# A change to a kernel

A Trainium2 kernel in raw Bass. Each change is traced through the code before it is run; then its result is given, and at the end why.

## The inputs

From the reference program:

~~~python
D_MODEL = 1024
BATCH = 1
SEQ = 512
DEPTH = 1
HEAD_DIM = 64
NORM_EPS = 1e-6
RWKV_HEADS = 8
RWKV_WIDTH = RWKV_HEADS * HEAD_DIM
LORA_DECAY = 64
LORA_AAA = 64
LORA_GATE = 128
RWKV_COLS = 3 * RWKV_WIDTH + LORA_DECAY + LORA_AAA + LORA_GATE
RWKV_SPLITS = (RWKV_WIDTH, 2 * RWKV_WIDTH, 3 * RWKV_WIDTH,
               3 * RWKV_WIDTH + LORA_DECAY, 3 * RWKV_WIDTH + LORA_DECAY + LORA_AAA)
RWKV_GN_EPS = 64e-5
CONV_WIDTH = 512
CONV_K = 3
CONV_COLS = 3 * CONV_WIDTH
ATTN_GROUPS = ((128, 1), (512, 4), (2048, 16))
HEADS_PER_GROUP = 4
ATTN_HEADS = HEADS_PER_GROUP * len(ATTN_GROUPS)
ATTN_WIDTH = ATTN_HEADS * HEAD_DIM
ATTN_COLS = 3 * ATTN_WIDTH
ATTN_OUT_WIDTH = HEADS_PER_GROUP * HEAD_DIM
ALIBI_MAX_EXP = 8.0
N_BRANCH = 3
GATE_COLS = N_BRANCH * D_MODEL
IN_COLS = RWKV_COLS + CONV_COLS + ATTN_COLS + GATE_COLS
IN_SPLITS = (RWKV_COLS, RWKV_COLS + CONV_COLS, RWKV_COLS + CONV_COLS + ATTN_COLS)
D_FF = ((8 * D_MODEL + 767) // 768) * 256
~~~

The reference program's inputs, by name, type and shape:

~~~text
x: float32 [1, 512, 1024]
norm_mix_pre: float32 [1, 1024]
norm_mix_post: float32 [1, 1024]
norm_ffn_pre: float32 [1, 1024]
norm_ffn_post: float32 [1, 1024]
w_in: float32 [1, 1024, 8704]
rwkv_mu: float32 [1, 1792]
rwkv_w0: float32 [1, 512]
rwkv_w_up: float32 [1, 64, 512]
rwkv_a0: float32 [1, 512]
rwkv_a_up: float32 [1, 64, 512]
rwkv_g_up: float32 [1, 128, 512]
rwkv_k_k: float32 [1, 512]
rwkv_k_a: float32 [1, 512]
rwkv_r_k: float32 [1, 8, 64]
rwkv_ln_w: float32 [1, 512]
rwkv_ln_b: float32 [1, 512]
conv_w: float32 [1, 3, 512]
w_branch: float32 [1, 1280, 1024]
w_out: float32 [1, 1024, 1024]
w_ffn_in: float32 [1, 1024, 5632]
w_ffn_out: float32 [1, 2816, 1024]
~~~

## The kernel

This version passes the check below. Parts that the changes do not touch are left out, as marked.

~~~python
import math
from contextlib import ExitStack
import concourse.bass as bass
from concourse import mybir
def hybrid_layer(nc, x, norm_mix_post, norm_ffn_pre, norm_ffn_post, w_in, rwkv_w_up, rwkv_a_up, rwkv_g_up,
                 rwkv_ln_w, rwkv_ln_b, w_branch, w_out, w_ffn_in, w_ffn_out, x_t, channel_params, out, spill):
    F = mybir.dt.float32
    R = mybir.dt.float32r
    I32 = mybir.dt.int32
    ALU = mybir.AluOpType
    ACT = mybir.ActivationFunctionType
    AX = mybir.AxisListType.X
    P = 128
    SEQ, D = x.shape[1], x.shape[2]
    NT = SEQ // P
    KT = D // P
    HD = 64
    RW = rwkv_ln_w.shape[1]
# ... lines 19 to 27 left out
    FT = w_ffn_out.shape[1] // P
    DFF = FT * P
    RT = 3 * NJ + 2
    GATE0 = w_in.shape[2] - 3 * D
    PROJ_T = GATE0 // P
    CONV_T = 0
    ATT_T = RT + 3 * CJ
    SPILL_CONV, SPILL_ATT, SPILL_GATE = 0, 3 * CJ, PROJ_T - RT
    BT = 2 * NJ + 2
    NORM_EPS, GN_EPS = 1e-6, 64e-5
# ... lines 38 to 42 left out
    SC = 256
    SLOT = KT * SC
    N_RWKV = RT * P // SC
# ... lines 46 to 50 left out
    N_MERGE, N_OUT, N_FIN, N_FOUT = D // SC, KT // 2, FT, FT // 2
# ... lines 52 to 54 left out
    S_FIN = S_OUT + N_OUT
    S_FOUT = S_FIN + N_FIN
    N_SLOTS = S_FOUT + N_FOUT
    C_MU = 0
    C_W0 = C_MU + RT
# ... lines 60 to 64 left out
    C_PRE = C_CONV + 3 * CJ
    C_FPRE = C_PRE + KT
    N_PARAMS = C_FPRE + KT
    N_UNSCALED = 5
    N_WARM = 10
# ... lines 70 to 76 stand in the diff
            return (4 * math.prod(shape[1:]) + 31) // 32 * 32
        def fixed(name, shape, dt=F):
            t = nc.alloc_sbuf_tensor_at(name, shape, dt, offset=top[0])
            top[0] += size(shape)
# ... lines 81 to 95 left out
        lora_up = fixed("lora_up", [P, RW])
        g_up = fixed("g_up", [P, RW])
        params = fixed("params", [P, 68])
        stat = fixed("stat", [P, 64])
# ... lines 100 to 108 left out
        AT_S = up32(RT * PITCH * 4)
        AT_C = up32((RT + CJ) * PITCH * 4)
        AT_Q = up32(ATT_T * PITCH * 4)
# ... lines 112 to 155 left out
        xm, o = arena("xm", [P, RT, P], AT_Q)
# ... lines 157 to 168 left out
        bkd, o = arena("bkd", [P, NJ, 2 * P], o)
# ... lines 170 to 192 left out
        f_hi, o = arena("f_hi", [P, FT, SEQ], 0, R)
        f_lo, o = arena("f_lo", [P, FT, SEQ], o, R)
        x1, o = arena("x1", [P, NT, D], o)
        gain_ffn, o = arena("gain_ffn", [P, D], o)
        f_sig, e = arena("f_sig", [P, SEQ], o)
        f_act, e = arena("f_act", [P, SEQ], e)
        squares, _ = arena("squares", [P, D], o)
        row, _ = arena("row", [P, D], e)
# ... lines 201 to 204 left out
        ps = ctx.enter_context(nc.psum_tensor("ps", [P, 8, SEQ], F))
# ... lines 206 to 210 left out
        def sem(name):
            return ctx.enter_context(nc.semaphore(name))
        raw_loaded = [sem("raw_loaded_even"), sem("raw_loaded_odd")]
        hi_ready, lo_ready, slot_used = sem("hi_ready"), sem("lo_ready"), sem("slot_used")
# ... lines 215 to 229 left out
        xin_loaded, gains_loaded, out_stored = sem("xin_loaded"), sem("gains_loaded"), sem("out_stored")
        gain_ffn_loaded = sem("gain_ffn_loaded")
        dve_chain, act_chain, pool_chain = sem("dve_chain"), sem("act_chain"), sem("pool_chain")
# ... lines 233 to 235 left out
        z_squared, x1_squared = sem("z_squared"), sem("x1_squared")
# ... lines 237 to 264 left out
        y_hi_ready, y_lo_ready = sem("y_hi_ready"), sem("y_lo_ready")
        att_tile_done = sem("att_tile_done")
        att_merged, pair_merged, merged_ready = sem("att_merged"), sem("pair_merged"), sem("merged_ready")
        branch_read = sem("branch_read")
        z_tile_done, z_root, x1_ready = sem("z_tile_done"), sem("z_root"), sem("x1_ready")
# ... lines 270 to 275 stand in the diff
            return proj[:, j0:j0 + n, lo:lo + width]
        def head_of(gi, hh, which):
            rows, j = slice(HD * (hh % 2), HD * (hh % 2) + HD), hh // 2
            return proj[rows, ATT_T + which * AJ + 2 * gi + j, PAD:PAD + SEQ]
        def sort_tokens(ap):
# ... lines 281 to 294 left out
        MT_PAIRS = [(0, 2), (1, 3), (4, 6), (5, 7)]
        mt_bank = lambda h: (1, 2, 3, 1)[[h in pair for pair in MT_PAIRS].index(True)]
# ... lines 297 to 300 left out
        own = [slice(HD * c, HD * c + HD) for c in range(2)]
        other = [own[1], own[0]]
# ... lines 303 to 333 left out
        row_diag = lora_up[:].rearrange("p (t c) -> p t c", t=NT)
        row_ones = chunk_run[:, 0:P]
        z_of = lambda t: ps[:, 2 * t:2 * t + 2].rearrange("p a b -> p (a b)")
# ... lines 337 to 343 left out
            def link(self, ins):
                self.k += 1
                ins.then_inc(self.sem, 1)
                self.eng.wait_ge(self.sem, self.turn * self.per + self.base + self.k)
# ... lines 348 to 355 left out
        def _(sp):
# ... lines 357 to 361 left out
            def load(n, parts):
                b = par(n)
                if not (isinstance(n, int) and n < 2):
                    sp.wait_ge(lo_ready, lo_of(n - 2))
                for dst, src in parts:
                    sp.dma_start(dst, src).then_inc(raw_loaded[b], 16)
# ... lines 368 to 371 left out
            sp.dma_start(params[:, 0:N_PARAMS], channel_params).then_inc(params_loaded, 16)
            xt = x_t.rearrange("(k p) t -> p k t", p=P)
            for i, (k0, k1) in enumerate(PIECES):
                sp.dma_start(x_ct[:, k0:k1], xt[:, k0:k1]).then_inc(piece_loaded[i], 16)
                sp.dma_start(half8(0)[:, k0:k1], wi[0][:, k0:k1]).then_inc(piece_loaded[i], 16)
                sp.dma_start(half8(1)[:, k0:k1], wi[1][:, k0:k1]).then_inc(second_loaded[i], 16)
            sp.dma_start(lora_up[0:HD, :], rwkv_w_up[0]).then_inc(ups_loaded, 16)
            sp.dma_start(lora_up[HD:P, :], rwkv_a_up[0]).then_inc(ups_loaded, 16)
            sp.dma_start(g_up[:], rwkv_g_up[0]).then_inc(ups_loaded, 16)
            sp.dma_start(ln_wb[:, 0], rwkv_ln_w.broadcast_to((P, RW))).then_inc(ln_loaded, 16)
            sp.dma_start(ln_wb[:, 1], rwkv_ln_b.broadcast_to((P, RW))).then_inc(ln_loaded, 16)
# ... lines 383 to 389 left out
            sp.wait_ge(xm_ready.sem, NT)
            for b in range(2):
                sp.wait_ge(spilled[b], 16 * (3 * CJ // 4))
            sp.dma_start(cols(CONV_T, 3 * CJ), sd[:, SPILL_CONV:SPILL_CONV + 3 * CJ]).then_inc(conv_loaded, 16)
# ... lines 394 to 396 left out
            sp.wait_ge(y_ready.sem, NT)
            for b in range(2):
                sp.wait_ge(spilled[b], 16 * ((3 * CJ + 3 * AJ + 3) // 4))
            for which in range(3):
                sp.dma_start(cols(ATT_T + which * AJ, 2), sd[:, SPILL_ATT + which * AJ:SPILL_ATT + which * AJ + 2]).then_inc(win_loaded, 16)
# ... lines 402 to 404 left out
            for which in range(3):
                sp.dma_start(cols(ATT_T + which * AJ + 2, AJ - 2),
# ... lines 407 to 410 left out
            def load_gates(g):
                for br in range(2):
                    sp.dma_start(g_ab[:, g % 2, br], gate[br][:, 2 * g:2 * g + 2]).then_inc(g_ab_loaded[g % 2], 16)
# ... lines 414 to 418 left out
            sp.wait_ge(pv_done, N_PAIRS)
            sp.wait_ge(spilled[1 - last], SPILLED[1 - last])
            sp.wait_ge(spilled[last], SPILLED[last] - 16)
            sp.dma_start(g_att[:, 0:KT // 2], gate[2][:, 0:KT // 2]).then_inc(g_att_loaded[0], 16)
            sp.wait_ge(spilled[last], SPILLED[last])
            sp.dma_start(g_att[:, KT // 2:KT], gate[2][:, KT // 2:KT]).then_inc(g_att_loaded[1], 16)
            load_merge(1)
            sp.wait_ge(y_lo_ready, BT)
            load_gates(0)
            load_gates(1)
            for g in range(2, N_MERGE):
                load_merge(g)
                sp.wait_ge(pair_merged, g - 1)
                load_gates(g)
            for m in range(N_OUT):
                par.b = (S_OUT + m) % 2
                load(S_OUT + m, [(half2(par.b), wo[m])])
                if m == 0:
                    sp.wait_ge(slot_used, S_ATT + 1)
                    sp.dma_start(x_in[:], x[0].rearrange("(t p) d -> p t d", p=P)).then_inc(xin_loaded, 16)
                    sp.dma_start(gain_mix[:], norm_mix_post.broadcast_to((P, D))).then_inc(gains_loaded, 16)
                if m == 1:
                    sp.wait_ge(slot_used, S_OUT)
                    sp.wait_ge(pair_merged, N_MERGE)
                    sp.dma_start(gain_pre[:], norm_ffn_pre.broadcast_to((P, D))).then_inc(gains_loaded, 16)
            sp.dma_start(gain_ffn[:], norm_ffn_post.broadcast_to((P, D))).then_inc(gain_ffn_loaded, 16)
            wf2 = w_ffn_in[0].rearrange("(k p) (half n two c) -> n two half p k c", p=P, c=P, half=2, two=2)
            with sp.Fori(0, N_FIN // 2, 1) as i:
                for b in range(2):
                    par.b = (S_FIN + b) % 2
                    dst = w_raw[:, par.b].rearrange("p (k half c) -> p k half c", k=KT, half=2)
                    load(i * 2 + (S_FIN + b), [(dst[:, :, 0], wf2[i, b, 0]), (dst[:, :, 1], wf2[i, b, 1])])
# ... lines 451 to 457 stand in the diff
            if i is None:
                return value
            return i * (stride // 2 * (32 if n >= S_FIN else 16)) + value
        @block.gpsimd
        def _(pool):
# ... lines 463 to 470 left out
            for i, (k0, k1) in enumerate(PIECES):
                c = slice(k0 * SC, k1 * SC)
# ... lines 473 to 547 left out
        def _(act):
# ... lines 549 to 551 left out
            def high(n, loaded, b):
                act.wait_ge(raw_loaded[b], loaded)
                if not (isinstance(n, int) and n < 2):
                    act.wait_ge(slot_used, n - 1)
                s.copy(w_hi[:, b], w_raw[:, b]).then_inc(hi_ready, 1)
            def root_mean_square(src, junk, c, root, squared, n, done):
                s.activation(junk, src, ACT.Square, accum_out=stat[:, c:c + 1]).then_inc(squared, 1)
                act.wait_ge(squared, n)
                s.activation(stat[:, root:root + 1], stat[:, c:c + 1], ACT.Sqrt, bias=stat[:, S_EPS:S_EPS + 1],
                             scale=1.0 / D).then_inc(done, 1)
            def z_root_of(t, turn, slots):
                if t < NT - 1:
                    act.wait_ge(z_tile_done, turn * (NT - 1) + t + 1)
                else:
                    act.wait_ge(slot_used, slots)
                root_mean_square(z_of(t), squares[:], S_Z + t, (S_SIGMA, S_Z)[turn] + t, z_squared, turn * NT + t + 1, z_root)
# ... lines 568 to 577 left out
            for i, (k0, k1) in enumerate(PIECES):
# ... lines 579 to 581 left out
                for k in range(k0, k1):
                    s.activation(b_hi[:, k], x_ct[:, k], ACT.Copy,
                                 scale=params[:, C_PRE + k:C_PRE + k + 1]).then_inc(b_hi_ready, 1)
                act.wait_ge(second_loaded[i], 16)
                s.copy(w_hi[:, 1, c], w_raw[:, 1, c]).then_inc(second_hi_ready if k1 < KT else hi_ready, 1)
            for k in range(KT):
                if k >= 3:
                    act.wait_ge(sq_added, k - 2)
                s.activation(sq_x[:, k % 2] if k else sq_sum[:], x_ct[:, k], ACT.Square).then_inc(sq_made, 1)
# ... lines 591 to 593 left out
            s.activation(rstd_x[:], ps[:, 6], ACT.Sqrt, bias=stat[:, S_EPS:S_EPS + 1], scale=1.0 / D).then_inc(root_x_ready, 1)
# ... lines 595 to 603 left out
            def rwkv(T):
# ... lines 605 to 609 left out
                def evacuate(q):
# ... lines 611 to 616 left out
                    else:
                        act.wait_ge(slot_used, T * PER_T + (N_RWKV + k + 1))
# ... lines 619 to 629 left out
                def lora_inputs(turn):
                    act.wait_ge(xm_ready.sem, xm_ready.at(turn))
                    s.activation(xm[0:HD, RT - 2], xm[0:HD, RT - 2], ACT.Tanh).then_inc(lora_ready.sem, 1)
                    s.activation(xm[:, RT - 1], xm[:, RT - 1], ACT.Sigmoid).then_inc(gate_ready.sem, 1)
# ... lines 634 to 636 left out
                s.activation(sq[:], kk[:], ACT.Square).then_inc(sq_ready.sem, 1)
# ... lines 638 to 646 left out
                s.activation(sq[:], sq[:], ACT.Sqrt).then_inc(norm_ready.sem, 1)
# ... lines 648 to 653 left out
                s.activation(cum[:], cum[:], ACT.Exp, scale=DECAY).then_inc(exps_ready.sem, 1)
# ... lines 655 to 691 left out
                s.activation(y2[:], y1[:], ACT.Square).then_inc(y_sq.sem, 1)
                need(y_var)
                s.activation(small[:, 48:48 + NH], small[:, 48:48 + NH], ACT.Sqrt).then_inc(y_std.sem, 1)
# ... lines 695 to 701 left out
                dst = y_a[:].rearrange("p j (t c) -> p j t c", c=P)[:, :, T]
# ... lines 703 to 714 left out
            def keep(i):
# ... lines 716 to 720 left out
                else:
                    act.wait_ge(slot_used, n + 1)
# ... lines 723 to 729 left out
            def exponents(u):
                kind, hh = u // HG, u % HG
                act.wait_ge(scores_max, u + 1)
                for t in range(NT):
                    c = slice(2 * P * t + (P if kind == 0 and t == 0 else 0), 2 * P * (t + 1))
                    last = s.activation(p_buf[:, u % 4, c], p_buf[:, u % 4, c], ACT.Exp, bias=less_top(u)[:, t:t + 1],
                                        accum_out=sum_of(kind, t)[:, hh:hh + 1])
# ... lines 737 to 802 left out
            z_root_of(0, 0, S_FIN)
            z_root_of(1, 0, S_FIN)
# ... lines 805 to 807 left out
            z_root_of(2, 0, S_FIN)
            z_root_of(3, 0, S_FIN)
# ... lines 810 to 814 left out
            def ffn_in(i):
                for b in range(2):
# ... lines 817 to 822 left out
                    dst = f_hi[:].rearrange("p (n two) t -> p n two t", two=2)
                    s.copy(dst[:, i, b], f_act[:]).then_inc(f_hi_ready, 1)
            with act.Fori(0, N_FIN // 2 - 1, 1) as i:
                ffn_in(i)
# ... lines 827 to 849 stand in the diff
            link(v.tensor_scalar(params[:, C_OMKA:C_OMKA + NJ], params[:, C_KA:C_KA + NJ], -1.0, 1.0, ALU.mult, ALU.add))
            pre = [params[:, C_PRE + k:C_PRE + k + 1] for k in range(KT)]
            for k in range(KT):
                dve.wait_ge(b_hi_ready, k + 1)
                v.scalar_tensor_tensor(out=b_lo[:, k], in0=x_ct[:, k], scalar=pre[k], in1=b_hi[:, k].bitcast(F),
                                       op0=ALU.mult, op1=ALU.subtract).then_inc(b_lo_ready, 1)
                for i, (k0, k1) in enumerate(PIECES):
                    if k == k1 - 1:
                        c = slice(k0 * SC, k1 * SC)
# ... lines 859 to 865 left out
            link(v.memset(proj[:, 0:RT, 0:PAD], 0.0))
            for k in range(1, KT):
# ... lines 868 to 870 left out
                v.tensor_tensor(sq_sum[:], sq_sum[:], sq_x[:, k % 2], ALU.add).then_inc(sq_added, 1)
# ... lines 872 to 874 left out
            def unscaled_out(n):
                dve.wait_ge(slot_used, n + 1)
# ... lines 877 to 883 left out
            MIXED_AFTER = {N_RWKV - 3: (0, 2 * NJ), N_RWKV - 2: (2 * NJ, 3 * NJ), N_RWKV - 1: (3 * NJ, RT)}
            def mix_tokens(T, j0, j1):
# ... lines 886 to 890 left out
                if j3 > j0:
                    to = xm[:, j0:j3].rearrange("p (q two j) t -> p q two j t", two=2, j=NJ // 2)
                    parts.append((to[:, :, 0], [shifted(lo, 0, 2)[:, :, 0] for lo in (PAD - 1, PAD)]))
                    for b in range(2):
                        parts.append((to[:, :, 1, :, HD * b:HD * b + HD], [shifted(lo, 1 - b, 2 - b)[:, :, 1] for lo in (PAD - 1, PAD)]))
                if j1 > j3:
                    parts.append((xm[:, j3:j1], [proj[:, j3:j1, lo + T * P:lo + T * P + P] for lo in (PAD - 1, PAD)]))
                for dst, (before, now) in parts:
                    last = v.tensor_tensor(dst, before, now, ALU.subtract)
                link(last)
                link(v.tensor_tensor(xm[:, js], xm[:, js], over(params[:, C_MU + j0:C_MU + j1], (P, j1 - j0, P)), ALU.mult))
                for dst, (before, now) in parts:
                    last = v.tensor_tensor(dst, dst, now, ALU.add)
                return last
            slope = [2.0 ** (-8.0 * (a + 1) / (HG * NG)) for a in range(HG * NG)]
            def window_bias():
# ... lines 907 to 911 left out
                for hh in range(HG):
                    last = v.scalar_tensor_tensor(out=bias_win[:, hh], in0=dist_f[:], scalar=-slope[hh],
                                                  in1=mask_f[:], op0=ALU.mult, op1=ALU.add)
# ... lines 915 to 940 left out
            for n in range(2, N_RWKV):
                if n < N_UNSCALED:
                    unscaled_out(n)
                else:
                    dve.wait_ge(slot_used, n + 1)
# ... lines 946 to 984 left out
            def rwkv(T):
# ... lines 986 to 1025 left out
                for c in range(2):
                    to = small[:, 64 + 8 * c:72 + 8 * c].rearrange("p (j h) -> p j h", h=2)
# ... lines 1028 to 1049 left out
                def first(lv):
                    return first_half[lv](tt[:]).rearrange("p h n b -> p (h n) b")
                link(masked(0, first_half[0](wt[:])))
                v.tensor_tensor(first(0), first(0), qb[:].rearrange("p h (n b) -> p (h n) b", b=1),
                                ALU.add).then_inc(pairs_ready.sem, 1)
# ... lines 1055 to 1062 left out
                for lv in range(1, LEVELS - 1):
# ... lines 1064 to 1072 left out
                    for a, hs, to, landed in LANDED:
                        dst = first_half[lv](tt[to, hs]).rearrange("p h n b -> p (h n) b")
# ... lines 1075 to 1090 left out
                else:
                    mix_tokens(T + 1, 0, RT).then_inc(xm_ready.sem, 1)
# ... lines 1093 to 1116 left out
                v.tensor_scalar(small[:, 48:48 + NH], small[:, 48:48 + NH], 1.0 / HD, GN_EPS, ALU.mult, ALU.add).then_inc(y_var.sem, 1)
# ... lines 1118 to 1203 left out
            for j in range(2):
# ... lines 1205 to 1208 left out
                v.tensor_tensor(y_c[:, j], y_c[:, j], term, ALU.add).then_inc(y_c_ready, 1)
            dve.wait_ge(y_c_ready, 2)
            low_parts(2 * NJ, BT)
            for k in range(KT):
# ... lines 1213 to 1215 left out
                else:
                    dve.wait_ge(slot_used, S_ATT + 1)
                v.tensor_tensor(merged[:, k], ps[:, k % 4], g_att[:, k], ALU.mult).then_inc(att_merged, 1)
            dve.wait_ge(att_merged, KT)
            for g in range(N_MERGE):
                dve.wait_ge(slot_used, S_MERGE[g] + 1)
# ... lines 1222 to 1243 left out
            def z_with_gains(t):
                dve.wait_ge(z_squared, t + 1)
                link(v.tensor_tensor(z_gained[:, t % 2], z_of(t), gain_both[:], ALU.mult))
            def widened(t):
                dve.wait_ge(z_root, t + 1)
                for half in range(2):
                    c = slice(half * SEQ, (half + 1) * SEQ)
                    v.scalar_tensor_tensor(out=x1_wide[:, t, c], in0=x_gained[:, t, c], scalar=sigma(t), in1=z_gained[:, t % 2, c],
                                           op0=ALU.mult, op1=ALU.add).then_inc(wide_ready, 1)
# ... lines 1253 to 1258 left out
            def z_to_x1(t):
                link(v.tensor_tensor(x1[:, t], z_of(t), gain_mix[:], ALU.mult))
            def x1_of(t):
                link(v.reciprocal(z_rstd(t), sigma(t)))
                v.scalar_tensor_tensor(out=x1[:, t], in0=x1[:, t], scalar=z_rstd(t), in1=x_in[:, t],
                                       op0=ALU.mult, op1=ALU.add).then_inc(x1_ready, 1)
# ... lines 1265 to 1291 left out
            def ffn_in(i):
                for b in range(2):
                    n = i * 2 + b
                    bank = (S_FIN + b) % 2 * 2
                    dve.wait_ge(slot_used, n + S_FIN + 1)
# ... lines 1297 to 1303 left out
                    lo_ = f_lo[:].rearrange("p (n two) t -> p n two t", two=2)
                    hi_ = f_hi[:].rearrange("p (n two) t -> p n two t", two=2)
                    v.tensor_tensor(lo_[:, i, b], f_act[:], hi_[:, i, b].bitcast(F), ALU.subtract).then_inc(f_lo_ready, 1)
                    dve.wait_ge(f_lo_ready, n + 1)
            ch.loop(2)
            with dve.Fori(0, N_FIN // 2, 1) as i:
                ch.begin(i)
# ... lines 1311 to 1318 stand in the diff
            def three(dst, w0, w1, a0, a1, first, last):
                t_.matmul(dst, w0, a0, start=first, stop=False)
                t_.matmul(dst, w0, a1, start=False, stop=False)
                return t_.matmul(dst, w1, a0, start=False, stop=last)
            def part_ready(n, q):
                pe.wait_ge(lo_ready, lo_of(n, q))
            def by_channel(n, b, bank, ahi, alo, col_tiles=(0, 1)):
                wh = w_hi[:, b].rearrange("p (k c) -> p k c", k=KT)
                wl = w_lo[:, b].rearrange("p (k c) -> p k c", k=KT)
                for m in col_tiles:
                    c = slice(m * P, (m + 1) * P)
                    for k in range(KT):
                        if m == 0 and k % 2 == 0:
# ... lines 1332 to 1343 stand in the diff
                        last = three(ps[:, 2 * t + half], ahi(k)[:, s_], alo(k)[:, s_], wh[:, k, c], wl[:, k, c],
                                     first and k == 0, final and k == 1)
                return last
            def turn_wide(t):
                for half in range(2):
# ... lines 1349 to 1351 left out
                    for k in range(KT // 2):
                        c = slice((4 * half + k) * P, (4 * half + k + 1) * P)
                        last = t_.transpose(ps[:, turn_bank(t, half), k * P:(k + 1) * P], x1_wide[:, t, c], ident[:])
                    last.then_inc(turned, 1)
            def first_slots(n, ks, col_tiles):
                wh, wl = [w[:, n].rearrange("p (k c) -> p k c", k=KT) for w in (w_hi, w_lo)]
                for k in ks:
# ... lines 1359 to 1363 left out
            for _ in range(N_WARM):
                t_.matmul(ps[:, 7, 0:P], all_ones[:], all_ones[:], start=True, stop=True)
            TOGETHER = 4
            for i, (k0, k1) in enumerate(PIECES):
# ... lines 1368 to 1371 left out
                for k in range(k0, k1):
                    pe.wait_ge(b_lo_ready, k + 1)
                    last = first_slots(0, (k,), range(2))
                if i < TOGETHER:
                    pe.wait_ge(second_lo_ready, i + 1)
                    first_slots(1, range(k0, k1), range(2))
            last.then_inc(slot_used, 1)
            late = range(PIECES[TOGETHER][0], KT)
            pe.wait_ge(lo_ready, lo_of(1))
            first_slots(1, late, range(2)).then_inc(slot_used, 1)
            pe.wait_ge(sq_added, KT - 1)
            t_.matmul(ps[:, 6], all_ones[:], sq_sum[:], start=True, stop=True).then_inc(sum_done, 1)
            for n in range(2, N_RWKV):
# ... lines 1385 to 1388 left out
                ahi, alo = (b_hi, b_lo) if n < N_UNSCALED else (a_hi, a_lo)
                by_channel(n, n % 2, 2 * (n % 3), ahi, alo).then_inc(slot_used, 1)
            pe.wait_ge(consts_ready, 1)
            pe.wait_ge(ups_loaded, 48)
            def rwkv(T):
                def need(sig_, k=0):
                    pe.wait_ge(sig_.sem, sig_.at(T, k))
                def heads(t, h):
                    r = slice(HD * (h % 2), HD * (h % 2) + HD)
                    return t[r, h // 2]
                def part(h, half):
                    return ps[own[lands(h, half)], h // 4, h % 4 * (HD // 2):(h % 4 + 1) * (HD // 2)]
                steps = iter(range(2 * PER_T * KT * 3))
                def fill_steps(count):
                    for _ in range(count):
# ... lines 1404 to 1413 left out
                        last = t_.matmul(ps[:, 6 + half], w[:, kt, half * P:(half + 1) * P], a,
                                         start=(kt == 0 and step == 0), stop=(kt == KT - 1 and step == 2))
                        if kt == KT - 1 and step == 2:
                            last.then_inc(slot_used if half else first_tile, 1)
                def fill(count):
                    fill_steps(3 * count)
                def loras(turn):
# ... lines 1421 to 1428 stand in the diff
                    t_.matmul(ps[:, 2], xm[:, RT - 1], g_up[:], start=True, stop=True).then_inc(g_done.sem, 1)
                if T == 0:
                    fill(10)
                    loras(0)
# ... lines 1433 to 1436 left out
                t_.matmul(ps[:, 3], head_ones[:], sq[:].rearrange("p j t -> p (j t)"), start=True, stop=True).then_inc(ssq_done.sem, 1)
                fill(28 if T == 0 else 30)
                need(ops_ready)
                for dst, src in ((4, bkd[:, :, 0:P]), (5, bkd[:, :, P:2 * P]), (0, xm[:, 2 * NJ:3 * NJ])):
                    for j in range(NJ):
                        last = t_.transpose(ps[:, dst, j * P:(j + 1) * P], src[:, j], ident[:])
                last.then_inc(toks_done.sem, 1)
                need(g_ready)
                for j in range(NJ):
# ... lines 1446 to 1457 stand in the diff
                need(rk_ready)
                need(pairs_ready)
                y_of = lambda r, h, b: ps[r, y_bank(h, b), h // 2 * HD:(h // 2 + 1) * HD]
                for h in range(NH):
                    for half in range(2):
                        col = NJ * HD + h // 2
                        last = t_.matmul(ps[own[half], 3 + h % 2, col:col + 1], heads(rk, h)[:, own[half]],
                                         head_ones[own[h % 2], HD * (h % 2):HD * (h % 2) + 1], start=True, stop=True)
                last.then_inc(bonus_done.sem, 1)
                for h, half in FOUR_TILES:
                    last = t_.matmul(ps[own[lands(h, half)], h // 4, h % 4 * HD:(h % 4 + 1) * HD], mt[own[half], h, 2 - half],
                                     tt[own[half], h], start=True, stop=True)
                last.then_inc(excess_done.sem, 1)
                for h in range(NH):
                    for b in range(2):
                        t_.matmul(y_of(other[b], h, b), mt[own[b], h, 1 + b], uv[own[b], b, h], start=(h < 2), stop=False,
                                  skip_group_check=True)
                fill_steps(8)
                for lv in range(1, LEVELS - 1):
                    need(excess_turned, lv - 1)
                    for h, half in FOUR_TILES:
                        last = t_.matmul(part(h, half), wt[own[half], h], qb[own[half], h], start=True, stop=True)
# ... lines 1480 to 1482 left out
                for h, half in FOUR_TILES:
                    last = t_.matmul(part(h, half), mt[own[half], h, 2 - half], tt[own[half], h, 0:HD // 2], start=True, stop=True)
# ... lines 1485 to 1487 left out
                for h, half in TILES:
                    last = t_.matmul(ps[HD * half:HD * half + HD // 2, h // 4, h % 4 * (HD // 2):(h % 4 + 1) * (HD // 2)],
                                     qb[own[half], h], wt[own[half], h, HD // 2:HD], start=True, stop=True)
# ... lines 1491 to 1493 left out
                for c in range(2):
# ... lines 1495 to 1498 left out
                    for h in range(NH):
                        b = at(h, c)
                        for half in range(2):
                            col = b * P + half * HD
                            last = t_.matmul(y_of(own[half], h, b), heads(ar, h)[:, col:col + HD], state[own[h % 2], h // 2, h % 2],
# ... lines 1504 to 1508 left out
                    for h in HEADS:
                        ru = other[at(h, c)]
                        lands_at = own[at(h, c)] if h % 2 else ru
                        last = t_.matmul(ps[lands_at, h % 2, h // 2 * HD:(h // 2 + 1) * HD], wt[ru, h], xs[ru, h], start=True, stop=True)
# ... lines 1513 to 1515 left out
                    for h in range(NH):
                        r, b = own[h % 2], at(h, c)
                        last = t_.matmul(ps[r, 1, h // 2 * HD:(h // 2 + 1) * HD], bk_tok[:, b, h // 2, r], uv[:, b, h],
                                         start=True, stop=True)
                    last.then_inc(s_done.sem, 1)
                    for h in HEADS:
                        b = at(h, c)
                        last = t_.matmul(y_of(own[b], h, b), mt[:, h, 3 * b], uv[:, b, h], start=False, stop=True,
# ... lines 1524 to 1537 left out
                for j in range(NJ):
                    last = t_.transpose(ps[:, 5, j * P:(j + 1) * P], y1[:, 2 * j:2 * j + 2].rearrange("p h v -> p (h v)"), ident[:])
# ... lines 1540 to 1543 left out
            def fill_left(count):
                for _ in range(count):
# ... lines 1546 to 1558 left out
                    last = t_.matmul(ps[:, LEFT_BANK[i]], w[:, kt, half * P:(half + 1) * P], a,
                                     start=(kt == 0 and step == 0), stop=(kt == KT - 1 and step == 2))
                    if kt == KT - 1 and step == 2:
                        last.then_inc(slot_used if half else first_tile, 1)
            def turn_values(t0, bank):
                for t in range(t0, t0 + 2):
                    vt = cols(ATT_T + 2 * AJ + t)[:, 0]
                    for blk in range(NT):
                        last = t_.transpose(ps[:, bank + t - t0, blk * P:(blk + 1) * P], vt[:, blk * P:(blk + 1) * P], ident[:])
                    last.then_inc(v_turned, 1)
            def scores(p):
                kind, j = p // 2, p % 2
                if p >= 1:
# ... lines 1572 to 1584 stand in the diff
                if u >= 1:
                    pe.wait_ge(probs_t_ready, u)
                for i, (n, k, g) in enumerate(blocks(u // HG)):
                    last = t_.transpose(ps[:, 4 + i // 4, i % 4 * P:(i % 4 + 1) * P],
                                        p_buf[:, u % 4, in_scores(u // HG, n, k, g)], ident[:])
                last.then_inc(probs_turned, 1)
            def outputs(p):
# ... lines 1592 to 1598 left out
                for i, (n, k, g) in enumerate(bl):
                    for e in range(2):
                        rows = slice(HD * e, HD * e + HD)
                        vt = cols(ATT_T + 2 * AJ + 2 * g + j)[:, 0, k * P + HD * e:k * P + HD * e + HD]
                        last = t_.matmul(ps[rows, 6, n * P:(n + 1) * P], vt, pt_buf[:, e, i * P:(i + 1) * P],
# ... lines 1604 to 1642 left out
            for kind in range(NK):
                for t in range(NT):
                    c = (kind * NT + t) * HG
                    last = t_.transpose(ps[0:SUMS + HG, kind, t * P:(t + 1) * P], small[:, c:c + SUMS + HG], ident[:])
# ... lines 1647 to 1677 left out
            merge(0, MERGE[4:]).then_inc(slot_used, 1)
# ... lines 1679 to 1682 left out
            for m in range(KT):
# ... lines 1684 to 1690 left out
                last.then_inc(att_tile_done if m < KT - 1 else slot_used, 1)
            for g in range(1, N_MERGE):
                merge(g, MERGE).then_inc(slot_used, 1)
            def out_unit(m, t, ks=(0, 1)):
                return by_token(S_OUT + m, (S_OUT + m) % 2, lambda k: a_hi[:, 2 * m + k], lambda k: a_lo[:, 2 * m + k],
                                m == 0, m == N_OUT - 1, t, ks, ready=t != (2 if m == 0 else 0))
            for m in range(N_OUT - 2):
# ... lines 1698 to 1702 left out
                last.then_inc(slot_used, 1)
# ... lines 1704 to 1708 left out
            out_unit(m, 0).then_inc(z_tile_done, 1)
            out_unit(m - 1, 2)
            out_unit(m, 1).then_inc(z_tile_done, 1)
            turn_wide(0)
            out_unit(m - 1, 3).then_inc(slot_used, 1)
            out_unit(m, 2, (0,))
            turn_wide(1)
            out_unit(m, 2, (1,)).then_inc(z_tile_done, 1)
            out_unit(m, 3).then_inc(slot_used, 1)
            def first_ffn(tokens, col, ks):
# ... lines 1719 to 1721 left out
                c = slice(col * P, (col + 1) * P)
                for k in ks:
                    if tokens.start == 0 and col == 0 and k % 2 == 0:
                        part_ready(S_FIN, k // 2)
                    last = three(ps[:, 2 * b + col, tokens], wh[:, k, c], wl[:, k, c], a_hi[:, k, tokens], a_lo[:, k, tokens],
# ... lines 1727 to 1738 left out
            first_ffn(late, 1, range(KT)).then_inc(slot_used, 1)
# ... lines 1740 to 1742 left out
            for t in range(NT):
                last = t_.matmul(ps[:, 4, t * P:(t + 1) * P], row_ones, row_diag[:, t], start=True, stop=True)
            last.then_inc(rows_spread, 1)
            by_channel(n, par, 2 * par, a_hi, a_lo, (1,)).then_inc(slot_used, 1)
            def ffn_in(i):
                for b in range(2):
# ... lines 1749 to 1751 left out
                    by_channel(n + S_FIN, par, 2 * par, a_hi, a_lo).then_inc(slot_used, 1)
            with pe.Fori(1, N_FIN // 2, 1) as i:
                ffn_in(i)
            pe.wait_ge(f_read, N_FIN - 1)
            last_pair = (S_FOUT - 1) % 2
            for m in range(N_FOUT):
                pe.wait_ge(f_lo_ready, 2 * m + 2)
# ... lines 1759 to 1766 stand in the diff
_INS = ["x", "norm_mix_post", "norm_ffn_pre", "norm_ffn_post", "w_in", "rwkv_w_up", "rwkv_a_up", "rwkv_g_up", "rwkv_ln_w", "rwkv_ln_b",
        "w_branch", "w_out", "w_ffn_in", "w_ffn_out", "x_t", "channel_params"]
_PARAMS = ["rwkv_mu", "rwkv_w0", "rwkv_a0", "rwkv_k_k", "rwkv_k_a", "rwkv_r_k", "conv_w", "norm_mix_pre", "norm_ffn_pre"]
def kernel(**inputs):
# ... lines 1771 to 1788 left out
~~~

## The check

Each version is built for the chip and then run in the instruction-level simulator with its race detector on. The run must end, and the outputs must be finite and agree with the reference within bounds. A version can fail by a data race, a semaphore race, a deadlock, NaN or inf, wrong values, a read of memory that it has not written, or a refusal by the build. The simulator fills memory that was never written with NaN and refuses most reads of bytes that still belong to an earlier tile.

## Change 1, to the kernel above

~~~diff
--- before.py
+++ after.py
@@ -70,7 +70,7 @@
     PIECES = [(0, 1), (1, 2), (2, 3), (3, 4), (4, 6), (6, KT)]
     C_OMKA = 64
     C_BLOCK = 62
-    S_X, S_SIGMA, S_Z, S_EPS, S_SCRAP = 0, 8, 16, 60, 56
+    S_X, S_SIGMA, S_Z, S_EPS, S_SCRAP, S_HALF = 0, 8, 16, 60, 56, 48
     with ExitStack() as ctx:
         top = [(nc.sbuf_base + 127) // 128 * 128]
         def size(shape):
@@ -270,6 +270,7 @@
         f_gate_ready, f_read = sem("f_gate_ready"), sem("f_read")
         silu_sig, f_act_ready, f_hi_ready, f_lo_ready = sem("silu_sig"), sem("f_act_ready"), sem("f_hi_ready"), sem("f_lo_ready")
         row_ready = sem("row_ready")
+        z_half_done, half_squared, half_bias = sem("z_half_done"), sem("half_squared"), sem("half_bias")
         SPILLED = [16 * sum(1 for n in range(N_RWKV, N_WIN) if (n - N_RWKV) % 2 == b) for b in range(2)]
         block = ctx.enter_context(nc.Block())
         def cols(j0, n=1, lo=PAD, width=SEQ):
@@ -451,7 +452,15 @@
             for m in range(N_FOUT):
                 par.b = (S_FOUT + m) % 2
                 load(S_FOUT + m, [(half2(par.b), wd[m])])
-            sp.wait_ge(out_stored, 16 * NT)
+            to = out[0].rearrange("(t p) d -> p t d", p=P)
+            for t in range(NT - 1):
+                sp.wait_ge(row_ready, t + 1)
+                sp.dma_start(to[:, t], x1[:, t]).then_inc(out_stored, 16)
+            for half in range(2):
+                sp.wait_ge(row_ready, NT + half)
+                c = slice(half * SEQ, (half + 1) * SEQ)
+                sp.dma_start(to[:, NT - 1, c], x1[:, NT - 1, c]).then_inc(out_stored, 16)
+            sp.wait_ge(out_stored, 16 * (NT + 1))
         def raw_value(n, i=None, stride=2):
             extra = sum(1 for m in range(S_FIN, min(n + 1, S_FOUT)) if m % 2 == n % 2)
             value = 16 * (n // 2 + n % 2 + extra)
@@ -827,23 +836,29 @@
             ffn_in(N_FIN // 2 - 1)
             for m in range(N_FOUT - 2):
                 high(S_FOUT + m + 2, raw_value(S_FOUT + m + 2), (S_FOUT + m) % 2)
-            for t in range(NT + 1):
-                if t < NT:
-                    z_root_of(t, 1, N_SLOTS)
-                if t > 0:
-                    act.wait_ge(row_ready, t)
-                    act.dma_start(out[0].rearrange("(t p) d -> t p d", p=P)[t - 1], x1[:, t - 1]).then_inc(out_stored, 16)
+            s.activation(stat[:, S_SCRAP:S_SCRAP + 1], stat[:, S_EPS:S_EPS + 1], ACT.Sqrt)
+            for t in range(NT - 1):
+                z_root_of(t, 1, N_SLOTS)
+            t = NT - 1
+            act.wait_ge(z_half_done, 1)
+            s.activation(squares[:, 0:SEQ], z_of(t)[:, 0:SEQ], ACT.Square, accum_out=stat[:, S_HALF:S_HALF + 1]).then_inc(half_squared, 1)
+            act.wait_ge(slot_used, N_SLOTS)
+            s.activation(squares[:, SEQ:D], z_of(t)[:, SEQ:D], ACT.Square, accum_out=stat[:, S_Z + t:S_Z + t + 1]).then_inc(z_squared, 1)
+            act.wait_ge(z_squared, 2 * NT)
+            act.wait_ge(half_bias, 1)
+            s.activation(stat[:, S_Z + t:S_Z + t + 1], stat[:, S_Z + t:S_Z + t + 1], ACT.Sqrt, bias=stat[:, S_HALF + 1:S_HALF + 2],
+                         scale=1.0 / D).then_inc(z_root, 1)
         @block.vector
         def _(dve):
             v = nc.vector
             ch = Chain(dve, dve_chain)
             link = ch.link
-            def add_normed(t, xin, gain, dst, done):
+            def root_inverted(t):
                 dve.wait_ge(z_root, NT + t + 1)
                 link(v.reciprocal(stat[:, S_Z + t:S_Z + t + 1], stat[:, S_Z + t:S_Z + t + 1]))
-                link(v.scalar_tensor_tensor(out=row[:], in0=z_of(t), scalar=stat[:, S_Z + t:S_Z + t + 1], in1=gain[:],
-                                            op0=ALU.mult, op1=ALU.mult))
-                v.tensor_tensor(dst[:, t], xin[:, t], row[:], ALU.add).then_inc(done, 1)
+            def row_out(t, c):
+                v.scalar_tensor_tensor(out=x1[:, t, c], in0=row[:, c], scalar=stat[:, S_Z + t:S_Z + t + 1], in1=x1[:, t, c],
+                                       op0=ALU.mult, op1=ALU.add).then_inc(row_ready, 1)
             v.memset(stat[:, S_EPS:S_EPS + 1], NORM_EPS).then_inc(eps_ready, 1)
             v.memset(all_ones[:], 1.0).then_inc(ones_ready, 1)
             dve.wait_ge(params_loaded, 16)
@@ -1311,8 +1326,25 @@
                 ffn_in(i)
             ch.end(N_FIN // 2)
             dve.wait_ge(gain_ffn_loaded, 16)
-            for t in range(NT):
-                add_normed(t, x1, gain_ffn, x1, row_ready)
+            for t in range(NT - 1):
+                dve.wait_ge(z_tile_done, (NT - 1) + t + 1)
+                if t > 0:
+                    dve.wait_ge(row_ready, t)
+                link(v.tensor_tensor(row[:], z_of(t), gain_ffn[:], ALU.mult))
+                root_inverted(t)
+                row_out(t, slice(0, D))
+            t, halves = NT - 1, (slice(0, SEQ), slice(SEQ, D))
+            dve.wait_ge(row_ready, t)
+            dve.wait_ge(z_half_done, 1)
+            v.tensor_tensor(row[:, halves[0]], z_of(t)[:, halves[0]], gain_ffn[:, halves[0]], ALU.mult)
+            dve.wait_ge(half_squared, 1)
+            v.tensor_scalar(stat[:, S_HALF + 1:S_HALF + 2], stat[:, S_HALF:S_HALF + 1], 1.0 / D, NORM_EPS,
+                            ALU.mult, ALU.add).then_inc(half_bias, 1)
+            dve.wait_ge(slot_used, N_SLOTS)
+            link(v.tensor_tensor(row[:, halves[1]], z_of(t)[:, halves[1]], gain_ffn[:, halves[1]], ALU.mult))
+            root_inverted(t)
+            for c in halves:
+                row_out(t, c)
         @block.tensor
         def _(pe):
             t_ = nc.tensor
@@ -1332,12 +1364,12 @@
                             part_ready(n, k // 2)
                         last = three(ps[:, bank + m], wh[:, k, c], wl[:, k, c], ahi[:, k], alo[:, k], k == 0, k == KT - 1)
                 return last
-            def by_token(n, b, ahi, alo, first, final, t, ks=(0, 1), ready=False):
+            def by_token(n, b, ahi, alo, first, final, t, ks=(0, 1), ready=False, halves=range(2)):
                 wh = w_hi[:, b].rearrange("p (k c) -> p k c", k=2)
                 wl = w_lo[:, b].rearrange("p (k c) -> p k c", k=2)
                 s_ = slice(t * P, (t + 1) * P)
                 for k in ks:
-                    for half in range(2):
+                    for half in halves:
                         if not ready:
                             part_ready(n, 2 * k + half)
                         c = slice(half * SEQ, (half + 1) * SEQ)
@@ -1421,8 +1453,10 @@
                     pe.wait_ge(lora_ready.sem, lora_ready.at(turn))
                     for j in range(NJ):
                         c = slice(j * P, (j + 1) * P)
-                        for half in range(2):
-                            last = t_.matmul(ps[:, half, c], lora_up[own[half], c], xm[own[half], RT - 2], start=True, stop=True)
+                        for side in range(2):
+                            for half in range(2):
+                                last = t_.matmul(ps[own[side], half, c], lora_up[own[half], c][:, own[side]], xm[own[half], RT - 2],
+                                                 start=True, stop=True)
                     last.then_inc(z_done.sem, 1)
                 def gate(turn):
                     pe.wait_ge(gate_ready.sem, gate_ready.at(turn))
@@ -1446,12 +1480,12 @@
                     if j == 2:
                         fill(4)
                         need(mt_ready, 0)
-                    for c in range(2):
+                    for c, side in ((0, 0), (0, 1), (1, 0), (1, 1)):
                         for h in (2 * j, 2 * j + 1):
-                            col = j % 2 * 2 * P + c * P
-                            last = t_.matmul(ps[:, mt_bank(h), col:col + P], heads(bkd, h)[:, c * P:(c + 1) * P],
+                            col, kb = j % 2 * 2 * P + c * P, c * P + side * HD
+                            last = t_.matmul(ps[own[side], mt_bank(h), col:col + P], heads(bkd, h)[:, kb:kb + HD],
                                              heads(ar, h)[:, c * P:(c + 1) * P], start=True, stop=True)
-                            if c == 1 and j % 2:
+                            if c == 1 and side == 1 and j % 2:
                                 last.then_inc(mt_done.sem, 1)
                 need(toks_ready)
                 fill_steps(19)
@@ -1572,13 +1606,13 @@
                     pe.wait_ge(scores_read, p)
                 for n in range(NT):
                     for gi in ((0,) if kind == 0 else (1, 2)):
-                        for e in range(2):
+                        for side, e in ((0, 0), (0, 1), (1, 0), (1, 1)):
                             q, k = head_of(gi, 2 * j + e, 0), head_of(gi, 2 * j + e, 1)
                             k0 = max(0, n - 1) if kind == 0 else n
                             c0 = 2 * P * n + (P if kind == 0 and n == 0 else 0) + (P * (gi - 1) if kind else 0)
-                            width = (n + 1 - k0) * P
-                            dst = ps[:, 2 * e + c0 // SEQ, c0 % SEQ:c0 % SEQ + width]
-                            last = t_.matmul(dst, q[:, n * P:(n + 1) * P], k[:, k0 * P:(n + 1) * P], start=True, stop=True)
+                            width, q0 = (n + 1 - k0) * P, n * P + side * HD
+                            dst = ps[own[side], 2 * e + c0 // SEQ, c0 % SEQ:c0 % SEQ + width]
+                            last = t_.matmul(dst, q[:, q0:q0 + HD], k[:, k0 * P:(n + 1) * P], start=True, stop=True)
                 last.then_inc(scores_done, 1)
             def turn_probs(u):
                 pe.wait_ge(probs_ready, u + 1)
@@ -1759,8 +1793,13 @@
                 for i, t in enumerate((2, 3, 1 - last_pair, last_pair) if m == 0 else range(NT)):
                     if m == 0 and t == last_pair:
                         pe.wait_ge(f_read, N_FIN)
-                    last = by_token(S_FOUT + m, (S_FOUT + m) % 2, lambda k: f_hi[:, 2 * m + k], lambda k: f_lo[:, 2 * m + k],
-                                    m == 0, m == N_FOUT - 1, t, ready=i > 0)
+                    unit = lambda halves: by_token(S_FOUT + m, (S_FOUT + m) % 2, lambda k: f_hi[:, 2 * m + k], lambda k: f_lo[:, 2 * m + k],
+                                                   m == 0, m == N_FOUT - 1, t, ready=i > 0, halves=halves)
+                    if m == N_FOUT - 1 and t == NT - 1:
+                        unit((0,)).then_inc(z_half_done, 1)
+                        last = unit((1,))
+                    else:
+                        last = unit(range(2))
                     if m == N_FOUT - 1 and t < NT - 1:
                         last.then_inc(z_tile_done, 1)
                 last.then_inc(slot_used, 1)
~~~

### Trace

1. Hunks in order.
   - `S_HALF = 48` names `stat` columns 48 and 49.
   - New semaphores are `z_half_done`, `half_squared` and `half_bias`.
   - SP takes over the output stores, split in two for the last tile.
   - ACT's tail loses its stores, gains a Sqrt into `S_SCRAP`, and squares tile 3 in halves.
   - DVE's `add_normed` becomes `root_inverted` and `row_out`. The multiply of `z_of(t)` by the gain moves ahead of the root.
   - `by_token` gains `halves`.
   - `loras`, the `mt` products and `scores` split each matmul's M=128 into two M=64 column tiles.
   - The last slot's final tile is issued as two units.

2. `loras`. The weights `lora_up[own[half], c][:, own[side]]` are 64 rows by 64 columns, and the output is `ps[own[side], half, c]`, 64 partitions by 128 columns. Could two row tiles meet in one bank? Row tile `half` writes only bank `half`, so bank 0 sees rows 0-63 and bank 1 rows 64-127. Each product has `start=True, stop=True`, so a clear of written-bits cannot lose a partial sum. `z_done` still goes on the last matmul.

3. `mt` products. For j=0, h=0 writes bank 1 and h=1 writes bank 2. For j=2, h=4 gives bank 3 and h=5 bank 1, behind `need(mt_ready, 0)`. Heads of opposite row tiles in one j use different banks. Columns `kb = c*P + side*HD` run 0, 64, 128, 192, and output partition `own[side]` is the key's place within its block, as the full product had it. The increment asks `c == 1 and side == 1 and j % 2`: two per odd j, the old count.

4. `scores`. At n=3, side=1, the query columns are 448 to 511, landing on partitions 64-127. The bank is `2 * e + c0 // SEQ`, so e=0 keeps to banks 0 and 1 and e=1 to banks 2 and 3. Values and places match the undivided product.

5. Last slot on PE. At m = N_FOUT-1, t=3, i=3, so `ready` is true and no `part_ready` is needed. The i=0 call over both halves already waited for parts 0 to 3. `unit((0,))` writes bank 6 for k=0,1 and ends with the stop, then increments `z_half_done`. `unit((1,))` writes bank 7, and `slot_used` follows. The skipped half of the loop leaves `last` defined.

6. Counts. `z_tile_done` is 3 after the first turn, so DVE's waits are 4, 5, 6, met by tiles 0, 1, 2. `z_squared` is 4, then 5, 6, 7 and 8, and `act.wait_ge(z_squared, 2 * NT)` asks 8. `z_root` reaches 8, which `root_inverted(3)` asks. `row_ready` goes 1, 2, 3, then 4 and 5; SP asks 1, 2, 3, 4, 5. `out_stored` totals 16·5. ACT's wait for `half_bias` is met by DVE, which needs only `half_squared`, issued earlier by ACT; no cycle forms.

7. Values. The half-0 sum goes to column 48; DVE makes column 49 = sum/D + eps, and ACT takes sqrt(sum1/D + column 49). That is the full RMS. Columns 48 and 49 are written before being read; other uses of `stat` in left-out lines are not printed. `row_out` gives z·gain·(1/rms) + x1, the old result.

8. SBUF order on DVE. Is `row` overwritten while still read? For t>0 `dve.wait_ge(row_ready, t)` waits for the previous `row_out`. For tile 3, `halves[0]` has no link, but the link on `halves[1]` follows it on the same in-order queue, as one link covers several writes in `mix_tokens`. SP stores a tile of `x1` only after its `row_ready`, and no later write hits that tile. `squares` overlays `f_sig` and `f_act`; PE's `f_lo_ready` waits precede `z_tile_done`, so DVE's reads of `f_act` are over.

9. PSUM in the tail. Tile t occupies banks 2t and 2t+1. For t=0, ACT runs `act.wait_ge(z_tile_done, turn * (NT - 1) + t + 1)`, that is 4, and then Square on `z_of(0)`. DVE runs `dve.wait_ge(z_tile_done, (NT - 1) + t + 1)`, also 4, and then `v.tensor_tensor(row[:], z_of(t), ...)`. What orders these two reads of banks 0 and 1? The deleted `add_normed` waited for `z_root` at NT+t+1, after ACT's Square. The new multiply precedes `root_inverted`, which now holds that wait. The `row_ready` wait concerns DVE's own earlier tile. Nothing printed separates them.

10. The same recurs for t=3. Both engines wait `z_half_done` 1 before reading bank 6, where DVE's `half_squared` wait comes only after its multiply. Both wait `slot_used` N_SLOTS before reading bank 7. By contrast, the first turn's `z_with_gains` has `dve.wait_ge(z_squared, t + 1)` before its `z_of(t)` read.

11. Does a read against a read count? The Trainium skill's PSUM page says two engines on one bank and quadrant at once raise a collision, ScalarE read with VectorE read included, and that colliding readers mostly get wrong data. All 128 partitions are read by both engines, so every quadrant is shared. PE raises no further objection: when tile t is read it writes later banks, and bank 7 while bank 6 is read.

12. Weighing. The split matmuls, counts, halves arithmetic and stores close. What stays open is DVE's multiply of `z_of(t)` against ACT's Square of the same banks, released by the same semaphore value for all four tiles. The forecast is a PSUM bank conflict reported as a data race. The remaining doubt is whether the detector treats two unordered reads of one bank as a conflict.

Verdict before the run: it fails with a data race (chance of passing: 38 in 100).

### Result

The version failed with a data race.

~~~text
PsumBankConflict: PSUM bank conflict (core 0): Activation READ(ps) and the earlier DVE READ(ps) both use PSUM bank 0, partitions 0-31, and nothing orders them: the earlier instruction is DVE instruction #718 and engine Activation is only synchronized with DVE instructions through #717.
Prior Instruction I-2479 : DVE TensorTensor wait:S[z_tile_done]>=4 out=[dt.float32@row_144_set:[[1024, 128], [1, 1024]]] in=[dt.float32@ps_set:[[4096, 128], [1, 1024]], dt.float32@gain_ffn_140_set:[[1024, 128], [1, 1024]]] op=AluOpType.mult  update:S[dve_chain]++1
Current Instruction I-1333 : ACT Activation wait:S[z_tile_done]>=4 out=[dt.float32@squares_143_set:[[1024, 128], [1, 1024]], dt.float32@stat_64_set+16:[[64, 128], [1, 1]]] in=[dt.float32@ps_set:[[4096, 128], [1, 1024]], 0, 1, 0] func=ActivationFunctionType.Square  update:S[z_squared]++1
~~~

## Trying a fix

Step 9 found it: DVE I-2479 and ACT I-1333 both start on `z_tile_done` >= 4 and read bank 0. Step 10's tile 3 pairs have the same slip. DVE must wait for ACT's Square, through `z_squared` or `half_squared`, before each gain multiply.

~~~diff
--- before.py
+++ after.py
@@ -1329,4 +1329,5 @@
             for t in range(NT - 1):
                 dve.wait_ge(z_tile_done, (NT - 1) + t + 1)
+                dve.wait_ge(z_squared, NT + t + 1)
                 if t > 0:
                     dve.wait_ge(row_ready, t)
@@ -1337,9 +1338,10 @@
             dve.wait_ge(row_ready, t)
             dve.wait_ge(z_half_done, 1)
-            v.tensor_tensor(row[:, halves[0]], z_of(t)[:, halves[0]], gain_ffn[:, halves[0]], ALU.mult)
             dve.wait_ge(half_squared, 1)
             v.tensor_scalar(stat[:, S_HALF + 1:S_HALF + 2], stat[:, S_HALF:S_HALF + 1], 1.0 / D, NORM_EPS,
                             ALU.mult, ALU.add).then_inc(half_bias, 1)
+            v.tensor_tensor(row[:, halves[0]], z_of(t)[:, halves[0]], gain_ffn[:, halves[0]], ALU.mult)
             dve.wait_ge(slot_used, N_SLOTS)
+            dve.wait_ge(z_squared, 2 * NT)
             link(v.tensor_tensor(row[:, halves[1]], z_of(t)[:, halves[1]], gain_ffn[:, halves[1]], ALU.mult))
             root_inverted(t)
~~~

Squares in the second turn raise `z_squared` to 5, 6, 7 and 8, so each DVE multiply now follows its Square; bank 6 follows `half_squared`. `half_bias` is produced before DVE waits for 8, and the last Square does not need it, so no cycle forms. The multiplies still precede the root waits. The remaining risk is a later fault in the tail, such as a `stat` column shared with left-out lines, which the first stop hid. Chance of passing: 88 in 100.

The patched version passed the check.

The run confirms that the two added waits and the multiply moved behind the `half_squared` wait are enough for the check; the patched version was not run on a chip, and no hunk was tested alone. It cures the fault. It gives up the overlap of Square and multiply on the same banks, and keeps the multiply ahead of the `z_root` wait. "DVE must wait for ACT's Square" is too strong: making ACT's Square wait for DVE's multiply would also order the reads.

## Why change 1 failed

The rule is in the Trainium skill's PSUM page: ScalarE and VectorE reading one bank and quadrant at once raise `PSUM_COLLISION`, and colliding readers mostly get wrong data. Overlapping reads would therefore harm a chip run (not run). Before the change, `add_normed` read `z_of(t)` only after `dve.wait_ge(z_root, NT + t + 1)`, which follows ACT's Square.

The trace in hindsight. The trace's forecast was right. Steps 9 and 11 decided it, and the result settles step 12's doubt whether the detector counts two reads. Recounted: `z_tile_done` 4, 5, 6; `z_squared` to 8; `row_ready` to 5; `out_stored` 80. In step 6 "only" is loose: before it issues the instruction that increments `half_bias`, DVE also passes its waits for `row_ready` 3 and `z_half_done` 1, and still no cycle forms. Step 10's tile 3 conflicts, banks 6 and 7, were not reached by the failing run; the patched version orders both. Step 7 left other uses of `stat` to unprinted lines, and step 8's claim about `f_act` rests partly on them; the patched version keeps both unchanged.

To carry over. When a change moves a VectorE read of PSUM ahead of a wait on ScalarE, check whether anything still orders it against ScalarE's accesses to the same bank and quadrant: two reads need an order too, given here by a semaphore that the first reader increments.
